# Gated hybrid block of mLSTM and DeltaNet heads with RMS norms

A Trainium2 kernel in Tile, and a series of changes to it. Each change is traced through the code, then its result is given.

The kernel normalises `x`, transposes it into the high and low parts `uh` and `ul`, and multiplies them by split weight pieces that `load_w` brings in through the tags `wr`, `wh` and `wl`. Twelve units in `UNITS` project four DeltaNet streams or eight mLSTM streams each, while generators such as `gates`, `dn_front_k`, `dn_back` and `ml_both` are advanced by `tick()` from inside the projection loops, so the tick count fixes the order in which their code is emitted. PE keeps that order through `manual_schedule`; the other engines may be rearranged, with Tile's tracked accesses and slot releases ordering producers and consumers. Head results go to `h_d` and tanh gates to `tg_d` in DRAM. The last phase multiplies by `w_out`, applies the gates, adds the residual and normalises once more.

## The inputs

The reference program's inputs, by name, type and shape:

~~~text
x: float32 [1, 512, 2048]
norm_w: float32 [1, 2048]
w_in: float32 [1, 2048, 20528]
ml_i_bias: float32 [1, 8]
ml_f_bias: float32 [1, 8]
ml_norm_w: float32 [1, 2048]
dn_conv_w: float32 [1, 4, 6144]
dn_a_log: float32 [1, 16]
dn_dt_bias: float32 [1, 16]
dn_norm_w: float32 [1, 128]
w_out: float32 [1, 4096, 2048]
final_norm_w: float32 [2048]
~~~

## The kernel

This version passes the check below.

~~~python
import math
from contextlib import ExitStack
import concourse.bass as bass
import concourse.tile as tile
from concourse import mybir
from concourse.masks import make_identity
from concourse._compat import with_exitstack
F32 = mybir.dt.float32
F32R = mybir.dt.float32r
AF = mybir.ActivationFunctionType
ALU = mybir.AluOpType
PSUM = mybir.MemoryType.PSUM if hasattr(mybir, "MemoryType") else bass.MemoryType.PSUM
DRAM = bass.MemoryType.DRAM
P = 128
S = 512
NC = S // P
D = 2048
KT = D // P
NB = 256
KP = 2
EPS = 1e-6
CAP = 15.0
MLH, DNH = 8, 16
ML_Q, ML_K, ML_V, ML_O, ML_Z = 0, 1024, 2048, 4096, 6144
ML_I = 8192
DN_Q, DN_K, DN_V, DN_Z = 8208, 10256, 12304, 14352
DN_B = 16400
GATE = 16432
BS = 32
NSYS = 32
UNITS = [("d", 0), ("d", 1), ("m", 0), ("d", 2), ("d", 3), ("m", 1),
         ("d", 4), ("d", 5), ("m", 2), ("d", 6), ("d", 7), ("m", 3)]
@with_exitstack
def hybrid_block(
    ctx: ExitStack,
    tc: tile.TileContext,
    x: bass.AP,
    norm_w: bass.AP,
    w_in: bass.AP,
    ml_i_bias: bass.AP,
    ml_f_bias: bass.AP,
    ml_norm_w: bass.AP,
    dn_conv_w: bass.AP,
    dn_a_log: bass.AP,
    dn_dt_bias: bass.AP,
    dn_norm_w: bass.AP,
    w_out: bass.AP,
    final_norm_w: bass.AP,
    out: bass.AP,
):
    nc = tc.nc
    ctx.enter_context(tc.manual_schedule(engines={mybir.EngineType.PE}))
    V, A, G, T = nc.vector, nc.scalar, nc.gpsimd, nc.tensor
    cp = ctx.enter_context(tc.tile_pool(name="cp", bufs=1))
    wp = ctx.enter_context(tc.tile_pool(name="wp", bufs=4))
    dr = ctx.enter_context(tc.tile_pool(name="dr", bufs=1, space=DRAM))
    rows_d = dr.tile([32, S], F32, tag="rows", name="rows_d")
    h_d = dr.tile([2 * KT, P, S], F32, tag="hd", name="h_d")
    tg_d = dr.tile([NC, P, 2 * D], F32, tag="tgd", name="tg_d")
    ident = cp.tile([P, P], F32, tag="ident", name="ident")
    make_identity(nc, ident)
    ones2 = cp.tile([P, 2], F32, tag="ones2", name="ones2")
    G.memset(ones2, 1.0)
    convc = cp.tile([P, 192], F32, tag="convc", name="convc")
    normc = cp.tile([P, 33], F32, tag="normc", name="normc")
    bia = cp.tile([P, 48], F32, tag="bia", name="bia")
    def load_params(tp, psp):
        nr = tp.tile([33, P], F32, tag="prow", name="nrow")
        nc.scalar.dma_start(nr[0:16, :], norm_w.rearrange("(a p) -> a p", p=P))
        nc.scalar.dma_start(nr[16:32, :], ml_norm_w.rearrange("(a p) -> a p", p=P))
        nc.scalar.dma_start(nr[32:33, :], dn_norm_w.rearrange("(a p) -> a p", p=P))
        cv = dn_conv_w.rearrange("j (a p) -> (j a) p", p=P)
        crs = []
        for i in range(2):
            cr = tp.tile([96, P], F32, tag="crow", name=f"crow{i}", bufs=2)
            nc.scalar.dma_start(cr, cv[i * 96:(i + 1) * 96, :])
            crs.append(cr)
        o = 0
        for ap, n in ((ml_i_bias, MLH), (ml_f_bias, MLH), (dn_a_log, DNH), (dn_dt_bias, DNH)):
            nc.scalar.dma_start(bia[:, o:o + n], ap.partition_broadcast(P))
            o += n
        pt = psp.tile([P, 512], F32, tag="wk", name="pprm")
        T.transpose(pt[:, 0:33], nr, ident[0:33, 0:33])
        for i in range(2):
            T.transpose(pt[:, 64 + 96 * i:160 + 96 * i], crs[i], ident[0:96, 0:96])
        V.tensor_copy(normc[:, 0:16], pt[:, 0:16])
        V.tensor_scalar(out=normc[:, 16:32], in0=pt[:, 16:32], scalar1=0.25, scalar2=None, op0=ALU.mult)
        V.tensor_scalar(out=normc[:, 32:33], in0=pt[:, 32:33], scalar1=0.5, scalar2=None, op0=ALU.mult)
        V.tensor_scalar(out=convc, in0=pt[:, 64:256], scalar1=0.5, scalar2=None, op0=ALU.mult)
    def split_hi(hi, src):
        A.copy(hi, src)
    def split_lo(lo, src, hi):
        V.tensor_tensor(out=lo, in0=src, in1=hi.bitcast(F32), op=ALU.subtract)
    def load_w(ap, nk, ncol):
        with tc.high_priority(offset=4000):
            raw = wp.tile([P, nk, ncol], F32, tag="wr", name="wr")
            hi = wp.tile([P, nk, ncol], F32R, tag="wh", name="wh")
            lo = wp.tile([P, nk, ncol], F32R, tag="wl", name="wl")
            nc.sync.dma_start(raw, ap.rearrange("(k p) n -> p k n", p=P))
            split_hi(hi, raw)
            split_lo(lo, raw, hi)
        return hi, lo
    def win_piece(kt0, col0):
        return load_w(w_in[kt0 * P:(kt0 + KP) * P, col0:col0 + NB], KP, NB)
    clock = {"t": 0}
    active = []
    def start(gen, wait=0):
        active.append([gen, clock["t"] + wait])
    def tick():
        clock["t"] += 1
        for r in list(active):
            if r[1] <= clock["t"]:
                try:
                    r[1] = clock["t"] + (next(r[0]) or 2)
                except StopIteration:
                    active.remove(r)
    ups = ExitStack()
    up = ups.enter_context(tc.tile_pool(name="up", bufs=1, side="right"))
    uh = up.tile([P, KT, S], F32R, tag="uh", name="uh")
    ul = up.tile([P, KT, S], F32R, tag="ul", name="ul")
    pss = ctx.enter_context(ExitStack())
    psj = pss.enter_context(tc.tile_pool(name="psj", bufs=3, space=PSUM))
    psw = pss.enter_context(tc.tile_pool(name="psw", bufs=3, space=PSUM))
    pso = pss.enter_context(tc.tile_pool(name="pso", bufs=2, space=PSUM))
    def proj_cm(col0, before=None):
        ps = [psj.tile([P, S], F32, tag="pj", name="pj") for _ in range(2)]
        for kt0 in range(0, KT, KP):
            hi, lo = win_piece(kt0, col0)
            if before is not None:
                before(kt0)
            for j in range(2):
                for k in range(KP):
                    kt = kt0 + k
                    wsl = slice(j * P, (j + 1) * P)
                    T.matmul(ps[j], hi[:, k, wsl], uh[:, kt, :], start=(kt == 0), stop=False)
                    T.matmul(ps[j], hi[:, k, wsl], ul[:, kt, :], start=False, stop=False)
                    T.matmul(ps[j], lo[:, k, wsl], uh[:, kt, :], start=False, stop=(kt == KT - 1))
                tick()
        return ps
    def proj_tm(col0):
        ps = [psj.tile([P, 2, NB], F32, tag="pj", name="pjt") for _ in range(2)]
        for kt0 in range(0, KT, KP):
            hi, lo = win_piece(kt0, col0)
            for c in range(NC):
                for k in range(KP):
                    kt = kt0 + k
                    o = ps[c // 2][:, c % 2, :]
                    tsl = slice(c * P, (c + 1) * P)
                    T.matmul(o, uh[:, kt, tsl], hi[:, k, :], start=(kt == 0 and c % 2 == 0), stop=False,
                             skip_group_check=True)
                    T.matmul(o, uh[:, kt, tsl], lo[:, k, :], start=False, stop=False, skip_group_check=True)
                    T.matmul(o, ul[:, kt, tsl], hi[:, k, :], start=False, stop=(kt == KT - 1),
                             skip_group_check=True)
                if c % 2:
                    tick()
        return ps
    p0s = ExitStack()
    p0 = p0s.enter_context(tc.tile_pool(name="p0", bufs=1))
    xts = []
    for c in range(NC):
        xt = p0.tile([P, D], F32, tag=f"x{c}", name=f"xt{c}")
        nc.sync.dma_start(xt, x[c * P:(c + 1) * P, :])
        xts.append(xt)
    load_params(p0, psw)
    ss = p0.tile([P, NC], F32, tag="ss", name="ss")
    rs = p0.tile([P, NC], F32, tag="rs", name="rs")
    mhalf = cp.tile([P, NC], F32, tag="mhalf", name="mhalf")
    G.memset(mhalf, -0.5)
    half = cp.tile([P, 2, NC], F32, tag="half", name="half")
    G.memset(half, 0.5)
    for c in range(NC):
        jk = p0.tile([P, D], F32, tag="jk", name="jk", bufs=1)
        A.activation(jk, xts[c], AF.Square, accum_out=ss[:, c:c + 1])
        V.tensor_scalar(out=rs[:, c:c + 1], in0=ss[:, c:c + 1], scalar1=1.0 / D, scalar2=EPS,
                        op0=ALU.mult, op1=ALU.add)
        G.tensor_tensor(out=rs[:, c:c + 1], in0=rs[:, c:c + 1], in1=mhalf[:, c:c + 1], op=ALU.pow)
        V.tensor_scalar(out=xts[c], in0=xts[c], scalar1=rs[:, c:c + 1], scalar2=None, op0=ALU.mult)
    def make_u(kt):
        pool, tg = ((psw, "wk"), (pso, "o"))[kt % 2]
        pt = pool.tile([P, S], F32, tag=tg, name="put")
        for c in range(NC):
            T.transpose(pt[:, c * P:(c + 1) * P], xts[c][:, kt * P:(kt + 1) * P], ident)
        A.activation(uh[:, kt, :], pt, AF.Copy, scale=normc[:, kt:kt + 1])
        V.scalar_tensor_tensor(out=ul[:, kt, :], in0=pt, scalar=normc[:, kt:kt + 1],
                               in1=uh[:, kt, :].bitcast(F32), op0=ALU.mult, op1=ALU.subtract)
    for kt in range(KT):
        make_u(kt)
    p0s.close()
    wks = ExitStack()
    wk = wks.enter_context(tc.tile_pool(name="wkp", bufs=2))
    acol = cp.tile([P, NC, MLH], F32, tag="acol", name="acol")
    emcol = cp.tile([P, NC, MLH], F32, tag="emcol", name="emcol")
    ngam = cp.tile([P, NC, DNH], F32, tag="ngam", name="ngam")
    negeg = cp.tile([P, NC, DNH], F32, tag="negeg", name="negeg")
    beta = cp.tile([P, NC, DNH], F32, tag="beta", name="beta")
    def gates():
        wg = wk.tile([P, KT, 48], F32, tag="aq", name="wg", bufs=4)
        wgh = wk.tile([P, KT, 48], F32R, tag="aq", name="wgh", bufs=4)
        wgl = wk.tile([P, KT, 48], F32R, tag="aq", name="wgl", bufs=4)
        nc.scalar.dma_start(wg[:, :, 0:16], w_in[:, ML_I:ML_I + 16].rearrange("(k p) n -> p k n", p=P))
        nc.scalar.dma_start(wg[:, :, 16:48], w_in[:, DN_B:DN_B + 32].rearrange("(k p) n -> p k n", p=P))
        split_hi(wgh, wg)
        split_lo(wgl, wg, wgh)
        yield 1
        pgt = psw.tile([P, NC, 48], F32, tag="wk", name="pgt")
        for c in range(NC):
            tsl = slice(c * P, (c + 1) * P)
            for kt in range(KT):
                T.matmul(pgt[:, c, :], uh[:, kt, tsl], wgh[:, kt, :], start=(kt == 0), stop=False)
                T.matmul(pgt[:, c, :], uh[:, kt, tsl], wgl[:, kt, :], start=False, stop=False)
                T.matmul(pgt[:, c, :], ul[:, kt, tsl], wgh[:, kt, :], start=False, stop=(kt == KT - 1))
        sml = wk.tile([P, 10, NC, 24], F32, tag="big", name="sml", bufs=3)
        gt = wk.tile([P, NC, 48], F32, tag="big", name="gt", bufs=3)
        V.tensor_copy(gt, pgt)
        tb = sml[:, 0, :, 0:16]
        A.activation(tb, gt[:, :, 16:32], AF.Tanh, scale=0.5)
        V.tensor_scalar(out=beta, in0=tb, scalar1=0.5, scalar2=0.5, op0=ALU.mult, op1=ALU.add)
        cf = sml[:, 1, :, 0:16]
        V.tensor_tensor(out=cf, in0=gt[:, :, 0:16], in1=bia[:, 0:16].unsqueeze(1).to_broadcast([P, NC, 16]), op=ALU.add)
        A.activation(cf, cf, AF.Tanh, scale=1.0 / CAP)
        y, e, z, z2, sr, sp = (sml[:, i] for i in range(2, 8))
        V.tensor_scalar(out=y[:, :, 0:8], in0=cf[:, :, 8:16], scalar1=-CAP, scalar2=None, op0=ALU.mult)
        V.tensor_tensor(out=y[:, :, 8:24], in0=gt[:, :, 32:48], in1=bia[:, 32:48].unsqueeze(1).to_broadcast([P, NC, 16]), op=ALU.add)
        V.tensor_scalar(out=cf[:, :, 0:8], in0=cf[:, :, 0:8], scalar1=CAP, scalar2=None, op0=ALU.mult)
        V.scalar_tensor_tensor(out=e, in0=y, scalar=-1.0, in1=y, op0=ALU.mult, op1=ALU.max)
        A.activation(e, e, AF.Exp, scale=-1.0)
        V.tensor_scalar(out=z, in0=e, scalar1=2.0, scalar2=None, op0=ALU.add)
        V.reciprocal(z, z)
        V.tensor_tensor(out=z, in0=z, in1=e, op=ALU.mult)
        V.tensor_tensor(out=z2, in0=z, in1=z, op=ALU.mult)
        V.tensor_scalar(out=sr, in0=z2, scalar1=2.0 / 17.0, scalar2=2.0 / 15.0, op0=ALU.mult, op1=ALU.add)
        for n in (13, 11, 9, 7, 5, 3, 1):
            V.tensor_tensor(out=sr, in0=sr, in1=z2, op=ALU.mult)
            V.tensor_scalar(out=sr, in0=sr, scalar1=2.0 / n, scalar2=None, op0=ALU.add)
        V.tensor_tensor(out=sr, in0=sr, in1=z, op=ALU.mult)
        V.scalar_tensor_tensor(out=sp, in0=y, scalar=0.0, in1=sr, op0=ALU.max, op1=ALU.add)
        V.tensor_scalar(out=sp[:, :, 0:8], in0=sp[:, :, 0:8], scalar1=-1.0, scalar2=None, op0=ALU.mult)
        ea = sml[:, 8, 0, 0:16]
        A.activation(ea, bia[:, 16:32], AF.Exp)
        V.scalar_tensor_tensor(out=sp[:, :, 8:24], in0=sp[:, :, 8:24], scalar=-1.0,
                               in1=ea.unsqueeze(1).to_broadcast([P, NC, 16]), op0=ALU.mult, op1=ALU.mult)
        yield 10
        pri = psw.tile([P, S], F32, tag="wk", name="pri")
        prf = psw.tile([P, S], F32, tag="wk", name="prf")
        prg = pso.tile([P, S], F32, tag="o", name="prg")
        for c in range(NC):
            tsl = slice(c * P, (c + 1) * P)
            T.transpose(pri[0:MLH, tsl], cf[:, c, 0:8], ident)
            T.transpose(prf[0:MLH, tsl], sp[:, c, 0:8], ident)
            T.transpose(prg[0:DNH, tsl], sp[:, c, 8:24], ident)
        def row(n, name, tag="g"):
            return wk.tile([n, S], F32, tag=tag, name=name, bufs=2 if tag in ("ke", "dm") else 4)
        ir, fr, gr = row(MLH, "ir"), row(MLH, "fr"), row(DNH, "gr", "dm")
        A.copy(ir, pri[0:MLH, :])
        V.tensor_copy(fr, prf[0:MLH, :])
        V.tensor_copy(gr, prg[0:DNH, :])
        msk = row(DNH, "msk", "ke")
        G.memset(msk, 1.0)
        G.memset(msk.rearrange("p (c t) -> p c t", t=P)[:, :, 0:1], 0.0)
        br, mr, gam = row(MLH, "br"), row(MLH, "mr"), row(DNH, "gam", "dm")
        V.tensor_tensor_scan(out=gam, data0=msk, data1=gr, initial=0.0, op0=ALU.mult, op1=ALU.add)
        nc.scalar.dma_start(rows_d[16:32, :], gam)
        V.tensor_tensor_scan(out=br, data0=msk[0:MLH, :], data1=fr, initial=0.0, op0=ALU.mult, op1=ALU.add)
        V.tensor_tensor_scan(out=mr, data0=fr, data1=ir, initial=0.0, op0=ALU.add, op1=ALU.max)
        nr, iw, ar, er = row(MLH, "nr", "ke"), row(MLH, "iw", "vn"), row(MLH, "ar", "vn"), row(MLH, "er", "vn")
        V.tensor_tensor(out=nr, in0=br, in1=mr, op=ALU.subtract)
        V.tensor_tensor(out=ar, in0=ir, in1=br, op=ALU.subtract)
        A.activation(er, mr, AF.Exp, scale=-1.0)
        A.activation(iw[:, 0:P], nr[:, 0:P], AF.Exp)
        for c in range(1, NC):
            A.activation(iw[:, c * P:(c + 1) * P], nr[:, c * P:(c + 1) * P], AF.Exp, bias=mr[:, c * P - 1:c * P])
        nc.scalar.dma_start(rows_d[0:8, :], nr)
        nc.scalar.dma_start(rows_d[8:16, :], iw)
        yield 6
        pc = psw.tile([P, NC, 32], F32, tag="wk", name="pc")
        for c in range(NC):
            tsl = slice(c * P, (c + 1) * P)
            T.transpose(pc[:, c, 16:32], gam[:, tsl], ident[0:DNH, 0:DNH])
            T.transpose(pc[:, c, 0:8], ar[:, tsl], ident[0:MLH, 0:MLH])
            T.transpose(pc[:, c, 8:16], er[:, tsl], ident[0:MLH, 0:MLH])
        A.activation(negeg, pc[:, :, 16:32], AF.Exp)
        V.tensor_scalar(out=ngam, in0=pc[:, :, 16:32], scalar1=-1.0, scalar2=None, op0=ALU.mult)
        V.tensor_scalar(out=negeg, in0=negeg, scalar1=-1.0, scalar2=None, op0=ALU.mult)
        V.tensor_copy(acol, pc[:, :, 0:8])
        V.tensor_copy(emcol, pc[:, :, 8:16])
    NYP, NTB = 3, 2
    yps, tbs, tas = [], [], []
    for i in range(NYP):
        t = wk.tile([P, S + 3], F32, tag=f"yp{i}", name=f"yp{i}", bufs=1)
        G.memset(t[:, 0:3], 0.0)
        yps.append(t)
    for i in range(NTB):
        t = wk.tile([P, NC, P], F32, tag=f"tb{i}", name=f"tb{i}", bufs=1)
        G.memset(t, 0.0)
        tbs.append(t)
        t = wk.tile([64, NC, 64], F32, tag=f"ta{i}", name=f"ta{i}", bufs=1)
        G.memset(t, 0.0)
        tas.append(t)
    cnt = {"yp": 0, "tb": 0}
    def row_bcast(r, name):
        t = wk.tile([P, NC, P], F32, tag="rb", name=name, bufs=3)
        G.dma_start(t.rearrange("p c t -> p (c t)"), rows_d[r, :].partition_broadcast(P))
        return t
    def bc(col, n):
        return col.unsqueeze(2).to_broadcast([P, NC, n])
    def conv_silu(ps, ct, dst):
        yp = yps[cnt["yp"] % NYP]
        cnt["yp"] += 1
        A.copy(yp[:, 3:S + 3], ps)
        V.tensor_scalar(out=dst, in0=yp[:, 3:S + 3], scalar1=convc[:, 144 + ct:145 + ct], scalar2=None, op0=ALU.mult)
        for j in (2, 1, 0):
            V.scalar_tensor_tensor(out=dst, in0=yp[:, j:j + S], scalar=convc[:, 48 * j + ct:48 * j + ct + 1], in1=dst,
                                   op0=ALU.mult, op1=ALU.add)
        th = wk.tile([P, S], F32, tag="th", name="th", bufs=3)
        A.activation(th, dst, AF.Tanh)
        V.scalar_tensor_tensor(out=dst, in0=th, scalar=1.0, in1=dst, op0=ALU.add, op1=ALU.mult)
    def silu2(ps, dst):
        th = wk.tile([P, S], F32, tag="th", name="thz", bufs=3)
        A.copy(dst, ps)
        A.activation(th, ps, AF.Tanh, scale=0.5)
        V.scalar_tensor_tensor(out=dst, in0=th, scalar=1.0, in1=dst, op0=ALU.add, op1=ALU.mult)
    def token_norms(kq, which, u, key):
        sqs = []
        for j in range(2):
            sq = wk.tile([P, S], F32, tag="th", name="sq", bufs=3)
            A.activation(sq, kq[j][:, which, :], AF.Square)
            sqs.append(sq)
        yield 5
        pn = psw.tile([P, 2, NC, 2], F32, tag="wk", name="pn")
        for j in range(2):
            for c in range(NC):
                T.matmul(pn[:, j, c, :], sqs[j][:, c * P:(c + 1) * P], ones2, start=True, stop=True)
        u[key] = pn[:, :, :, 0]
    def dn_front_k(hs, kq, u):
        for j in range(2):
            h = hs[j]
            rb = row_bcast(16 + h, "gb")
            dm = wk.tile([P, NC, P], F32, tag="dm", name="dm")
            G.affine_select(out=dm, in_=rb, pattern=[[0, NC], [1, P]], channel_multiplier=-1, base=0,
                            compare_op=ALU.is_ge, fill=-1e30)
            A.activation(rb, rb, AF.Exp)
            ge = wk.tile([P, NC], F32, tag="ge", name="ge", bufs=4)
            V.tensor_copy(ge, rb[:, :, P - 1])
            for c in range(NC):
                A.activation(dm[:, c, :], dm[:, c, :], AF.Exp, bias=ngam[:, c, h:h + 1])
            u["dm"].append((dm, rb, ge))
        yield from token_norms(kq, 0, u, "k2")
        nk = wk.tile([P, 2, NC], F32, tag="nk", name="nk")
        cs = wk.tile([P, 2, NC], F32, tag="cs", name="cs")
        V.tensor_scalar(out=nk, in0=u["k2"], scalar1=EPS, scalar2=None, op0=ALU.add)
        V.reciprocal(cs, nk)
        for j in range(2):
            V.tensor_tensor(out=cs[:, j, :], in0=cs[:, j, :], in1=beta[:, :, hs[j]], op=ALU.mult)
        u["nk"] = nk
        for j in range(2):
            dm, eg, ge = u["dm"][j]
            G.tensor_tensor(out=dm, in0=dm, in1=bc(cs[:, j, :], P), op=ALU.mult)
            kec = wk.tile([P, NC], F32, tag="kec", name="kec", bufs=4)
            G.tensor_copy(kec, dm[:, :, P - 1])
            u["kec"].append(kec)
        G.tensor_tensor(out=nk, in0=nk, in1=half, op=ALU.pow)
        yield 3
        ld = dr.tile([2 * NC, 4, BS, BS], F32, tag="ld", name="ld", bufs=2)
        for j in range(2):
            aq = wk.tile([P, NC, 2, P], F32, tag="aq", name="aq", bufs=4)
            u["aq"].append(aq)
            pk = psw.tile([P, NC, P], F32, tag="wk", name="pk")
            for c in range(NC):
                tsl = slice(c * P, (c + 1) * P)
                T.matmul(pk[:, c, :], kq[j][:, 0, tsl], kq[j][:, 0, tsl], start=True, stop=True)
            V.tensor_tensor(out=aq[:, :, 0, :], in0=pk, in1=u["dm"][j][0], op=ALU.mult)
            for b in range(4):
                bs = slice(b * BS, (b + 1) * BS)
                G.dma_start(ld[j * NC:(j + 1) * NC, b, :, :].rearrange("c s t -> s c t"), aq[bs, :, 0, bs])
            yield 1
        ls = wk.tile([NSYS, BS, BS], F32, tag="big", name="ls", bufs=3)
        G.dma_start(ls, ld.rearrange("g b s t -> (g b) s t"))
        xi = wk.tile([NSYS, BS, BS], F32, tag="big", name="xi", bufs=3)
        xif = xi.rearrange("p t m -> p (t m)")
        G.memset(xif, 0.0)
        G.memset(xif[:, 0:BS * BS:BS + 1], 1.0)
        yield 4
        for i in range(BS - 1):
            n, m = BS - 1 - i, i + 1
            tmp = wk.tile([NSYS, 256], F32, tag="tmp", name="tmp")
            tv = tmp[:, 0:n * m].rearrange("p (a b) -> p a b", b=m)
            V.tensor_tensor(out=tv, in0=ls[:, i, i + 1:BS].unsqueeze(2).to_broadcast([NSYS, n, m]),
                            in1=xi[:, i, 0:m].unsqueeze(1).to_broadcast([NSYS, n, m]), op=ALU.mult)
            V.tensor_tensor(out=xi[:, i + 1:BS, 0:m], in0=xi[:, i + 1:BS, 0:m], in1=tv, op=ALU.subtract)
            if i % 2:
                yield 1
        xt = wk.tile([NSYS, BS, BS], F32, tag="big", name="xt", bufs=3)
        G.tensor_copy(xt, xi.rearrange("p t m -> p m t"))
        xd = dr.tile([2, 2 * NC, P, BS], F32, tag="xd", name="xd", bufs=2)
        G.dma_start(xd[0].rearrange("g (b t) m -> (g b) t m", t=BS), xi)
        G.dma_start(xd[1].rearrange("g (b t) m -> (g b) t m", t=BS), xt)
        tn = wk.tile([P, 2 * NC, BS], F32, tag="tn", name="tn", bufs=1)
        tt = wk.tile([P, 2 * NC, BS], F32, tag="tt", name="tt", bufs=1)
        G.dma_start(tn, xd[0].rearrange("g p m -> p g m"))
        G.dma_start(tt, xd[1].rearrange("g p m -> p g m"))
        u.update(tn=tn, tt=tt)
    def dn_front_q(hs, kq, u):
        yield from token_norms(kq, 1, u, "q2")
        qe = wk.tile([P, 2, NC], F32, tag="qe", name="qe")
        V.tensor_scalar(out=qe, in0=u["q2"], scalar1=EPS, scalar2=EPS * P, op0=ALU.add, op1=ALU.mult)
        u["qe"] = qe
        for j in range(2):
            pk = psw.tile([P, NC, P], F32, tag="wk", name="pqk")
            for c in range(NC):
                tsl = slice(c * P, (c + 1) * P)
                T.matmul(pk[:, c, :], kq[j][:, 0, tsl], kq[j][:, 1, tsl], start=True, stop=True)
            dm, eg, ge = u["dm"][j]
            V.tensor_tensor(out=u["aq"][j][:, :, 1, :], in0=pk, in1=dm, op=ALU.mult)
            qt = kq[j][:, 1, :].rearrange("p (c t) -> p c t", t=P)
            G.tensor_tensor(out=qt, in0=qt, in1=eg, op=ALU.mult)
            u["qt"].append(qt)
            yield 1
    def dn_back(j, hs, kq, u):
        h = hs[j]
        aq, qt, kec, ge = u["aq"][j], u["qt"][j], u["kec"][j], u["dm"][j][2]
        nk, qe = u["nk"], u["qe"]
        pk = psw.tile([P, NC, P], F32, tag="wk", name="pkt")
        for c in range(NC):
            T.transpose(pk[:, c, :], kq[j][:, 0, c * P:(c + 1) * P], ident)
        ke = wk.tile([P, NC, P], F32, tag="ke", name="ke")
        V.tensor_tensor(out=ke, in0=pk, in1=bc(kec, P), op=ALU.mult)
        yield 1
        pv = psw.tile([P, NC, P], F32, tag="wk", name="pvt")
        for c in range(NC):
            T.transpose(pv[:, c, :], u["vt"][j][:, c * P:(c + 1) * P], ident)
        vn = wk.tile([P, NC, P], F32, tag="vn", name="vn", bufs=4)
        V.tensor_tensor(out=vn, in0=pv, in1=bc(nk[:, j, :], P), op=ALU.mult)
        yield 1
        tnj, ttj = u["tn"][:, j * NC:(j + 1) * NC, :], u["tt"][:, j * NC:(j + 1) * NC, :]
        tb = tbs[cnt["tb"] % NTB]
        ta = tas[cnt["tb"] % NTB]
        cnt["tb"] += 1
        for b in range(4):
            bs = slice(b * BS, (b + 1) * BS)
            G.tensor_copy(tb[bs, :, bs], ttj[bs])
        for b in range(2):
            bs = slice(b * BS, (b + 1) * BS)
            G.tensor_copy(ta[bs, :, bs], tnj[bs])
        p1 = psw.tile([P, NC, BS], F32, tag="wk", name="p1")
        for q in range(2):
            a0, a1 = slice(64 * q, 64 * q + 32), slice(64 * q + 32, 64 * q + 64)
            for c in range(NC):
                T.matmul(p1[a1, c, :], aq[a0, c, 0, a1], tnj[a0, c, :], start=True, stop=True)
        s1 = wk.tile([P, NC, BS], F32, tag="s1", name="s1")
        for q in range(2):
            a1 = slice(64 * q + 32, 64 * q + 64)
            A.mul(s1[a1], p1[a1], -1.0)
        yield 2
        p2 = psw.tile([P, 2, NC, BS], F32, tag="wk", name="p2")
        for c in range(NC):
            for q in range(2):
                a0, a1 = slice(64 * q, 64 * q + 32), slice(64 * q + 32, 64 * q + 64)
                T.matmul(p2[a0, 0, c, :], s1[a1, c, :], ttj[a1, c, :], start=True, stop=True)
            T.matmul(p2[32:64, 1, c, :], ttj[32:64, c, :], s1[32:64, c, :], start=True, stop=True)
        for q in range(2):
            a0, a1 = slice(64 * q, 64 * q + 32), slice(64 * q + 32, 64 * q + 64)
            A.copy(tb[a0, :, a1], p2[a0, 0])
        V.tensor_copy(ta[32:64, :, 0:32], p2[32:64, 1])
        yield 2
        p3 = psw.tile([P, NC, 64], F32, tag="wk", name="p3")
        for c in range(NC):
            T.matmul(p3[64:128, c, :], aq[0:64, c, 0, 64:128], ta[:, c, :], start=True, stop=True)
        s3 = wk.tile([P, NC, 64], F32, tag="s3", name="s3")
        A.mul(s3[64:128], p3[64:128], -1.0)
        yield 2
        p4 = psw.tile([P, NC, 64], F32, tag="wk", name="p4")
        for c in range(NC):
            T.matmul(p4[0:64, c, :], s3[64:128, c, :], tb[64:128, c, 64:128], start=True, stop=True)
        V.tensor_copy(tb[0:64, :, 64:128], p4[0:64])
        yield 2
        po = pso.tile([P, NC, P], F32, tag="o", name="po")
        ssq = wk.tile([P, NC], F32, tag="ssq", name="ssq")
        st = None
        for c in range(NC):
            tsl = slice(c * P, (c + 1) * P)
            if st is None:
                r = vn[:, c, :]
            else:
                pr = psw.tile([P, P], F32, tag="wk", name="pr")
                T.matmul(pr, kq[j][:, 0, tsl], st, start=True, stop=True)
                r = wk.tile([P, P], F32, tag="r", name="r")
                V.scalar_tensor_tensor(out=r, in0=pr, scalar=negeg[:, c, h:h + 1], in1=vn[:, c, :],
                                       op0=ALU.mult, op1=ALU.add)
                T.matmul(po[:, c, :], qt[:, c, :], st, start=True, stop=False)
                yield 2
            pw = psw.tile([P, P], F32, tag="wk", name="pw")
            T.matmul(pw, tb[:, c, :], r, start=True, stop=True)
            w = wk.tile([P, P], F32, tag="w", name="w")
            A.copy(w, pw)
            yield 2
            if c < NC - 1:
                pst = psw.tile([P, P], F32, tag="wk", name="pst")
                T.matmul(pst, ke[:, c, :], w, start=True, stop=True)
                sn = wk.tile([P, P], F32, tag="st", name="st", bufs=4)
                if st is None:
                    V.tensor_copy(sn, pst)
                else:
                    V.scalar_tensor_tensor(out=sn, in0=st, scalar=ge[:, c:c + 1], in1=pst,
                                           op0=ALU.mult, op1=ALU.add)
            T.matmul(po[:, c, :], aq[:, c, 1, :], w, start=(st is None), stop=True)
            if c < NC - 1:
                st = sn
                yield 2
        jk = wk.tile([P, P], F32, tag="jk", name="jk", bufs=1)
        for c in range(NC):
            A.activation(jk, po[:, c, :], AF.Square, accum_out=ssq[:, c:c + 1])
        V.scalar_tensor_tensor(out=ssq, in0=ssq, scalar=1.0 / P, in1=qe[:, j, :], op0=ALU.mult, op1=ALU.add)
        rsd = wk.tile([P, NC], F32, tag="rsd", name="rsd")
        G.tensor_tensor(out=rsd, in0=ssq, in1=mhalf, op=ALU.pow)
        os_ = wk.tile([P, NC, P], F32, tag="os", name="os")
        V.tensor_tensor(out=os_, in0=po, in1=bc(rsd, P), op=ALU.mult)
        yield 5
        pt = psw.tile([P, S], F32, tag="wk", name="pot")
        for c in range(NC):
            T.transpose(pt[:, c * P:(c + 1) * P], os_[:, c, :], ident)
        ht = u["g"][j]
        V.scalar_tensor_tensor(out=ht, in0=pt, scalar=normc[:, 32:33], in1=ht, op0=ALU.mult, op1=ALU.mult)
        G.dma_start(h_d[KT + h], ht)
    def dn_unit(p):
        hs = (2 * p, 2 * p + 1)
        dcol = p * NB
        u = {"aq": [], "qt": [], "kec": [], "vt": [], "g": [], "dm": []}
        kq = [wk.tile([P, 2, S], F32, tag="kq", name=f"kq{h}", bufs=4) for h in hs]
        ps = proj_cm(DN_K + dcol)
        for j in range(2):
            conv_silu(ps[j], 16 + hs[j], kq[j][:, 0, :])
        start(dn_front_k(hs, kq, u), 6 if p == 0 else 0)
        ps = proj_cm(DN_Q + dcol)
        for j in range(2):
            conv_silu(ps[j], hs[j], kq[j][:, 1, :])
        start(dn_front_q(hs, kq, u))
        ps = proj_cm(DN_V + dcol)
        for j in range(2):
            vt = wk.tile([P, S], F32, tag="vn", name="vt", bufs=4)
            conv_silu(ps[j], 32 + hs[j], vt)
            u["vt"].append(vt)
        ps = proj_cm(DN_Z + dcol)
        for j in range(2):
            g = wk.tile([P, S], F32, tag="g", name="gz", bufs=4)
            silu2(ps[j], g)
            u["g"].append(g)
        start(dn_back(0, hs, kq, u), 4)
        start(dn_back(1, hs, kq, u), 5)
    def ml_rec(j, hs, kq, u):
        h = hs[j]
        v1 = u["v1"][j]
        kT, qT = kq[j][:, 0, :], kq[j][:, 1, :]
        em, iwb = u["em"][j]
        psc = psw.tile([P, NC, P], F32, tag="wk", name="psc")
        for c in range(NC):
            tsl = slice(c * P, (c + 1) * P)
            T.matmul(psc[:, c, :], kT[:, tsl], qT[:, tsl], start=True, stop=True)
        qi = qT.rearrange("p (c t) -> p c t", t=P)
        G.tensor_tensor(out=qi, in0=qi, in1=iwb, op=ALU.mult)
        w = wk.tile([P, NC, P], F32, tag="vn", name="wm", bufs=4)
        V.tensor_tensor(out=w, in0=psc, in1=em, op=ALU.mult)
        yield 1
        pk = psw.tile([P, NC, P], F32, tag="wk", name="mpk")
        for c in range(NC):
            T.transpose(pk[:, c, :], kT[:, c * P:(c + 1) * P], ident)
        kw = wk.tile([P, NC, P], F32, tag="ke", name="kw")
        V.tensor_tensor(out=kw, in0=pk, in1=em[:, :, P - 1:P].to_broadcast([P, NC, P]), op=ALU.mult)
        yield 2
        hm = [wk.tile([P, NC, P], F32, tag="os", name="hm") for _ in range(2)]
        c1 = None
        for c in range(NC):
            pn = pso.tile([P, NB + 1], F32, tag="o", name="pnum")
            T.matmul(pn, w[:, c, :], v1[:, c, :], start=True, stop=(c1 is None))
            if c1 is not None:
                T.matmul(pn, qi[:, c, :], c1, start=False, stop=True)
            yield 1
            if c < NC - 1:
                pcs = psw.tile([P, NB + 1], F32, tag="wk", name="pcs")
                T.matmul(pcs, kw[:, c, :], v1[:, c, :], start=True, stop=True)
                cn = wk.tile([P, NB + 1], F32, tag="c1", name="c1")
                if c1 is None:
                    V.tensor_copy(cn, pcs)
                else:
                    V.scalar_tensor_tensor(out=cn, in0=c1, scalar=iwb[:, c, P - 1:P], in1=pcs,
                                           op0=ALU.mult, op1=ALU.add)
                c1 = cn
            jk = wk.tile([P, NB], F32, tag="jk", name="mjk", bufs=1)
            sm = wk.tile([P, 4], F32, tag="sm", name="sm", bufs=4)
            A.activation(jk, pn[:, 0:NB], AF.Square, accum_out=sm[:, 0:1])
            V.tensor_copy(sm[:, 1:2], pn[:, NB:NB + 1])
            V.scalar_tensor_tensor(out=sm[:, 2:3], in0=sm[:, 1:2], scalar=-1.0, in1=sm[:, 1:2],
                                   op0=ALU.mult, op1=ALU.max)
            V.tensor_tensor(out=sm[:, 2:3], in0=sm[:, 2:3], in1=emcol[:, c, h:h + 1], op=ALU.max)
            V.scalar_tensor_tensor(out=sm[:, 2:3], in0=sm[:, 2:3], scalar=EPS, in1=sm[:, 2:3],
                                   op0=ALU.mult, op1=ALU.mult)
            V.scalar_tensor_tensor(out=sm[:, 2:3], in0=sm[:, 0:1], scalar=1.0 / NB, in1=sm[:, 2:3],
                                   op0=ALU.mult, op1=ALU.add)
            G.tensor_tensor(out=sm[:, 3:4], in0=sm[:, 2:3], in1=mhalf[:, 0:1], op=ALU.pow)
            for i in range(2):
                V.tensor_scalar(out=hm[i][:, c, :], in0=pn[:, i * P:(i + 1) * P], scalar1=sm[:, 3:4],
                                scalar2=None, op0=ALU.mult)
            yield 4 if c < NC - 1 else 7
        u["hm"][j] = hm
    def ml_fin(j, hs, u):
        h = hs[j]
        hm = u["hm"][j]
        for i in range(2):
            pt = psw.tile([P, S], F32, tag="wk", name="mpt")
            for c in range(NC):
                T.transpose(pt[:, c * P:(c + 1) * P], hm[i][:, c, :], ident)
            kt = 2 * h + i
            ht = u["g"][j][i]
            V.scalar_tensor_tensor(out=ht, in0=pt, scalar=normc[:, 16 + kt:17 + kt], in1=ht,
                                   op0=ALU.mult, op1=ALU.mult)
            G.dma_start(h_d[kt], ht)
            yield 2
    def ml_both(hs, kq, u):
        for j in range(2):
            yield from ml_rec(j, hs, kq, u)
            yield from ml_fin(j, hs, u)
    def ml_unit(p):
        hs = (2 * p, 2 * p + 1)
        qcol, vcol = p * NB, 2 * p * NB
        u = {"v1": [], "em": [], "g": [], "hm": {}}
        kq = [wk.tile([P, 2, S], F32, tag="kq", name=f"mkq{h}", bufs=4) for h in hs]
        ps = proj_cm(ML_Q + qcol)
        for j in range(2):
            A.mul(kq[j][:, 1, :], ps[j], float(P) ** -0.5)
        ps = proj_cm(ML_K + qcol)
        for j in range(2):
            A.copy(kq[j][:, 0, :], ps[j])
        for j in range(2):
            g = [wk.tile([P, S], F32, tag="g", name="mg", bufs=4) for _ in range(2)]
            ps = proj_cm(ML_Z + vcol + j * NB)
            for i in range(2):
                silu2(ps[i], g[i])
            ps = proj_cm(ML_O + vcol + j * NB)
            for i in range(2):
                th = wk.tile([P, S], F32, tag="th", name="tho", bufs=3)
                A.activation(th, ps[i], AF.Tanh, scale=0.5)
                V.scalar_tensor_tensor(out=g[i], in0=th, scalar=1.0, in1=g[i], op0=ALU.add, op1=ALU.mult)
            u["g"].append(g)
        for j in range(2):
            ps = proj_tm(ML_V + vcol + j * NB)
            v1 = wk.tile([P, NC, NB + 1], F32, tag="aq", name="v1", bufs=4)
            G.memset(v1[:, :, NB:NB + 1], 1.0)
            for i in range(2):
                A.copy(v1[:, 2 * i:2 * i + 2, 0:NB], ps[i])
            u["v1"].append(v1)
            h = hs[j]
            rb = row_bcast(h, "nrb")
            iwb = row_bcast(8 + h, "iwb")
            em = wk.tile([P, NC, P], F32, tag="dm", name="em")
            G.affine_select(out=em, in_=rb, pattern=[[0, NC], [1, P]], channel_multiplier=-1, base=0,
                            compare_op=ALU.is_ge, fill=-1e30)
            for c in range(NC):
                A.activation(em[:, c, :], em[:, c, :], AF.Exp, bias=acol[:, c, h:h + 1])
            u["em"].append((em, iwb))
        start(ml_both(hs, kq, u), 5)
    start(gates())
    for kind, p in UNITS:
        (dn_unit if kind == "d" else ml_unit)(p)
    hh, hl = {}, {}
    def load_h(pool, base):
        hh[base] = pool.tile([P, KT, S], F32R, tag="hh", name=f"hh{base}")
        hl[base] = pool.tile([P, KT, S], F32R, tag="hl", name=f"hl{base}")
        for k in range(KT):
            raw = wp.tile([P, S], F32, tag="wr", name="hr")
            nc.sync.dma_start(raw, h_d[base + k])
            split_hi(hh[base][:, k, :], raw)
            split_lo(hl[base][:, k, :], raw, hh[base][:, k, :])
            yield 2
    h1s = ctx.enter_context(ExitStack())
    closed = False
    for b in range(2 * D // NB):
        ps = proj_tm(GATE + b * NB)
        for i in range(2):
            tg = wp.tile([P, 2, NB], F32, tag="tg", name="tgs", bufs=3)
            A.activation(tg, ps[i], AF.Tanh, scale=0.5)
            G.dma_start(tg_d[2 * i:2 * i + 2, :, b * NB:(b + 1) * NB].rearrange("c p n -> p c n"), tg)
        if not active and not closed:
            closed = True
            wks.close()
            h1p = h1s.enter_context(tc.tile_pool(name="h1p", bufs=1))
            start(load_h(h1p, 0))
            bp = h1s.enter_context(tc.tile_pool(name="bp", bufs=1))
            hf = bp.tile([P, NC, D], F32, tag="hf", name="hf")
            for c in range(NC):
                G.dma_start(hf[:, c, :], x[c * P:(c + 1) * P, :])
    while active:
        tick()
    ups.close()
    h2p = h1s.enter_context(tc.tile_pool(name="h2p", bufs=1, side="right"))
    ssf = bp.tile([P, NC, 4], F32, tag="ssf", name="ssf")
    NO = 512
    banks = (((psj, "pj"),) * 3 + ((psw, "wk"),), ((psw, "wk"),) * 2 + ((pso, "o"),) * 2)
    start(load_h(h2p, KT))
    for nb in range(D // NO):
        nsl = slice(nb * NO, (nb + 1) * NO)
        for br in range(2):
            base = br * KT
            ps = [pool.tile([P, NO], F32, tag=t, name="py") for pool, t in banks[br]]
            for kt in range(KT):
                hi, lo = load_w(w_out[(base + kt) * P:(base + kt + 1) * P, nsl], 1, NO)
                for c in range(NC):
                    tsl = slice(c * P, (c + 1) * P)
                    T.matmul(ps[c], hh[base][:, kt, tsl], hi[:, 0, :], start=(kt == 0), stop=False)
                    T.matmul(ps[c], hh[base][:, kt, tsl], lo[:, 0, :], start=False, stop=False)
                    T.matmul(ps[c], hl[base][:, kt, tsl], hi[:, 0, :], start=False, stop=(kt == KT - 1))
                    if c % 2:
                        tick()
            for c in range(NC):
                tg = wp.tile([P, NO], F32, tag="tg", name="tgl", bufs=3)
                G.dma_start(tg, tg_d[c, :, br * D + nb * NO:br * D + (nb + 1) * NO])
                V.scalar_tensor_tensor(out=tg, in0=tg, scalar=1.0, in1=ps[c], op0=ALU.add, op1=ALU.mult)
                V.scalar_tensor_tensor(out=hf[:, c, nsl], in0=tg, scalar=0.5, in1=hf[:, c, nsl],
                                       op0=ALU.mult, op1=ALU.add)
                if br == 1:
                    jk = wp.tile([P, NO], F32, tag="tg", name="fjk", bufs=3)
                    A.activation(jk, hf[:, c, nsl], AF.Square, accum_out=ssf[:, c, nb:nb + 1])
    fw = []
    for nb in range(D // NO):
        f = wp.tile([P, NO], F32, tag=("wr", "wh", "wl", "wr")[nb], name=f"fw{nb}")
        nc.sync.dma_start(f, final_norm_w[nb * NO:(nb + 1) * NO].partition_broadcast(P))
        fw.append(f)
    rf = bp.tile([P, NC], F32, tag="rf", name="rf")
    for c in range(NC):
        V.reduce_sum(out=rf[:, c:c + 1], in_=ssf[:, c, :], axis=mybir.AxisListType.X)
        V.tensor_scalar(out=rf[:, c:c + 1], in0=rf[:, c:c + 1], scalar1=1.0 / D, scalar2=EPS,
                        op0=ALU.mult, op1=ALU.add)
        G.tensor_tensor(out=rf[:, c:c + 1], in0=rf[:, c:c + 1], in1=mhalf[:, 0:1], op=ALU.pow)
        for nb in range(D // NO):
            nsl = slice(nb * NO, (nb + 1) * NO)
            V.scalar_tensor_tensor(out=hf[:, c, nsl], in0=hf[:, c, nsl], scalar=rf[:, c:c + 1], in1=fw[nb],
                                   op0=ALU.mult, op1=ALU.mult)
        nc.sync.dma_start(out[c * P:(c + 1) * P, :], hf[:, c, :])
_INS = ["x", "norm_w", "w_in", "ml_i_bias", "ml_f_bias", "ml_norm_w", "dn_conv_w",
        "dn_a_log", "dn_dt_bias", "dn_norm_w", "w_out", "final_norm_w"]
def kernel(**inputs):
    import numpy as _np
    import concourse.bacc as _bacc
    from concourse.bass_utils import run_bass_kernel_spmd as _run
    nc = _bacc.Bacc("TRN2", target_bir_lowering=False, num_devices=1)
    arrays, args = {}, []
    for name in _INS:
        a = _np.ascontiguousarray(inputs[name])
        if name != "final_norm_w":
            a = a.reshape(a.shape[1:])
        arrays[f"in_{name}_dram"] = a
        args.append(nc.dram_tensor(f"in_{name}_dram", a.shape, mybir.dt.from_np(a.dtype), kind="ExternalInput").ap())
    out = nc.dram_tensor("out_0_dram", (S, D), F32, kind="ExternalOutput").ap()
    with tile.TileContext(nc) as tc:
        hybrid_block(tc, *args, out)
    r = _run(nc, [arrays], core_ids=[0])
    return r.results[0]["out_0_dram"].reshape(1, S, D)
~~~

## The check

Each version is built for the chip and then run in the instruction-level simulator with its race detector on. The run must end, and the outputs must be finite and agree with the reference within bounds. A version can fail by a data race (a PSUM bank conflict among them), a semaphore race, a deadlock, NaN or inf, wrong values, a read of memory that it has not written, or a refusal by the build. The simulator fills memory that was never written with NaN and refuses most reads of bytes that still belong to an earlier tile. Tile gives a tile its slot at its first write; tiles of one tag take their slots in the order in which the code first writes them, while other ready work may be reordered; a deadlock over slots is found when the kernel is built.

## Change 1, to the kernel above

~~~diff
--- before.py
+++ after.py
@@ -387,8 +387,6 @@
             V.tensor_tensor(out=tv, in0=ls[:, i, i + 1:BS].unsqueeze(2).to_broadcast([NSYS, n, m]),
                             in1=xi[:, i, 0:m].unsqueeze(1).to_broadcast([NSYS, n, m]), op=ALU.mult)
             V.tensor_tensor(out=xi[:, i + 1:BS, 0:m], in0=xi[:, i + 1:BS, 0:m], in1=tv, op=ALU.subtract)
-            if i % 2:
-                yield 1
         xt = wk.tile([NSYS, BS, BS], F32, tag="big", name="xt", bufs=3)
         G.tensor_copy(xt, xi.rearrange("p t m -> p m t"))
         xd = dr.tile([2, 2 * NC, P, BS], F32, tag="xd", name="xd", bufs=2)
~~~

The change removes the `yield 1` after every second step of the substitution loop in `dn_front_k`, so all its steps are emitted within one tick. Two things are to be checked: whether each update of `xi` stays ordered between the `tmp` product it subtracts and the next step's read, and whether `dn_back`'s reads of `tn` and `tt` are emitted before the next unit's `dn_front_k` writes those one-slot tags.

Step `i` writes `tv` from `ls` and `xi`, subtracts `tv` from `xi[:, i + 1:BS, 0:m]`, and step `i + 1` reads row `i + 1` of `xi`. The yield emitted no instruction, so the code order of these DVE operations is unchanged. The Trainium skill's page "VectorE: DVE Perf Modes" says that consecutive issue does not make a same-engine read-after-write safe; here Tile takes the waits from the tracked accesses to `tmp` and `xi`. The 31 products share 2 `tmp` slots, and the product of step `i + 2` waits for its slot only on the subtraction of step `i`, emitted before it.

Let a unit begin at tick s. After unit 0, `dn_front_k` first runs at s+17, and its remaining yields of 5, 3, 1, 1 and 4 bring the writes of `tn` and `tt` to s+31, 15 ticks sooner than with the loop's yields. The preceding adjacent unit's two `dn_back` generators begin at s+4 and s+5 and make their last reads, the `p2` matmuls, at s+8 and s+9. An mLSTM unit between them adds 128 ticks. Every old read is therefore emitted before the new write, and the single slots are released.

Verdict: it passes the check.

Result: the version passed the check.

## Change 2, to the kernel above

~~~diff
--- before.py
+++ after.py
@@ -18,6 +18,9 @@
 KT = D // P
 NB = 256
 KP = 2
+NO = 512
+NRAW, NSPL = 4, 4
+RAHEAD, SAHEAD = 4, 2
 EPS = 1e-6
 CAP = 15.0
 MLH, DNH = 8, 16
@@ -49,7 +52,7 @@
     out: bass.AP,
 ):
     nc = tc.nc
-    ctx.enter_context(tc.manual_schedule(engines={mybir.EngineType.PE}))
+    ctx.enter_context(tc.manual_schedule(engines={mybir.EngineType.PE, mybir.EngineType.DVE, mybir.EngineType.Activation, mybir.EngineType.Pool}))
     V, A, G, T = nc.vector, nc.scalar, nc.gpsimd, nc.tensor
     cp = ctx.enter_context(tc.tile_pool(name="cp", bufs=1))
     wp = ctx.enter_context(tc.tile_pool(name="wp", bufs=4))
@@ -91,17 +94,44 @@
         A.copy(hi, src)
     def split_lo(lo, src, hi):
         V.tensor_tensor(out=lo, in0=src, in1=hi.bitcast(F32), op=ALU.subtract)
-    def load_w(ap, nk, ncol):
-        with tc.high_priority(offset=4000):
-            raw = wp.tile([P, nk, ncol], F32, tag="wr", name="wr")
-            hi = wp.tile([P, nk, ncol], F32R, tag="wh", name="wh")
-            lo = wp.tile([P, nk, ncol], F32R, tag="wl", name="wl")
-            nc.sync.dma_start(raw, ap.rearrange("(k p) n -> p k n", p=P))
-            split_hi(hi, raw)
-            split_lo(lo, raw, hi)
-        return hi, lo
-    def win_piece(kt0, col0):
-        return load_w(w_in[kt0 * P:(kt0 + KP) * P, col0:col0 + NB], KP, NB)
+    plan = []
+    for kind, p in UNITS:
+        if kind == "d":
+            cols = [b + p * NB for b in (DN_K, DN_Q, DN_V, DN_Z)]
+        else:
+            c0 = 2 * p * NB
+            cols = [ML_Q + p * NB, ML_K + p * NB, ML_Z + c0, ML_O + c0, ML_Z + c0 + NB, ML_O + c0 + NB,
+                    ML_V + c0, ML_V + c0 + NB]
+        plan += [("i", c, k) for c in cols for k in range(0, KT, KP)]
+    plan += [("i", GATE + b * NB, k) for b in range(2 * D // NB) for k in range(0, KT, KP)]
+    plan += [("o", nb * NO, br * KT + k) for nb in range(D // NO) for br in range(2) for k in range(KT)]
+    raws, parts = [], []
+    used = [0]
+    def load_raw():
+        kind, c, k = plan[len(raws)]
+        if kind == "i":
+            src, nk, n = w_in[k * P:(k + KP) * P, c:c + NB], KP, NB
+        else:
+            src, nk, n = w_out[k * P:(k + 1) * P, c:c + NO], 1, NO
+        raw = wp.tile([P, nk, n], F32, tag="wr", name="wr", bufs=NRAW)
+        nc.sync.dma_start(raw, src.rearrange("(k p) n -> p k n", p=P))
+        raws.append((raw, nk, n))
+    def split_next():
+        raw, nk, n = raws[len(parts)]
+        hi = wp.tile([P, nk, n], F32R, tag="wh", name="wh", bufs=NSPL)
+        lo = wp.tile([P, nk, n], F32R, tag="wl", name="wl", bufs=NSPL)
+        split_hi(hi, raw)
+        split_lo(lo, raw, hi)
+        parts.append((hi, lo))
+    def next_w(kind, c, k):
+        i = used[0]
+        assert plan[i] == (kind, c, k)
+        used[0] += 1
+        while len(raws) < min(len(plan), i + RAHEAD + 1):
+            load_raw()
+        while len(parts) < min(len(plan), i + SAHEAD + 1):
+            split_next()
+        return parts[i]
     clock = {"t": 0}
     active = []
     def start(gen, wait=0):
@@ -125,7 +155,7 @@
     def proj_cm(col0, before=None):
         ps = [psj.tile([P, S], F32, tag="pj", name="pj") for _ in range(2)]
         for kt0 in range(0, KT, KP):
-            hi, lo = win_piece(kt0, col0)
+            hi, lo = next_w("i", col0, kt0)
             if before is not None:
                 before(kt0)
             for j in range(2):
@@ -140,7 +170,7 @@
     def proj_tm(col0):
         ps = [psj.tile([P, 2, NB], F32, tag="pj", name="pjt") for _ in range(2)]
         for kt0 in range(0, KT, KP):
-            hi, lo = win_piece(kt0, col0)
+            hi, lo = next_w("i", col0, kt0)
             for c in range(NC):
                 for k in range(KP):
                     kt = kt0 + k
@@ -692,7 +722,6 @@
     ups.close()
     h2p = h1s.enter_context(tc.tile_pool(name="h2p", bufs=1, side="right"))
     ssf = bp.tile([P, NC, 4], F32, tag="ssf", name="ssf")
-    NO = 512
     banks = (((psj, "pj"),) * 3 + ((psw, "wk"),), ((psw, "wk"),) * 2 + ((pso, "o"),) * 2)
     start(load_h(h2p, KT))
     for nb in range(D // NO):
@@ -701,7 +730,7 @@
             base = br * KT
             ps = [pool.tile([P, NO], F32, tag=t, name="py") for pool, t in banks[br]]
             for kt in range(KT):
-                hi, lo = load_w(w_out[(base + kt) * P:(base + kt + 1) * P, nsl], 1, NO)
+                hi, lo = next_w("o", nb * NO, base + kt)
                 for c in range(NC):
                     tsl = slice(c * P, (c + 1) * P)
                     T.matmul(ps[c], hh[base][:, kt, tsl], hi[:, 0, :], start=(kt == 0), stop=False)
~~~

The change puts DVE, Activation and Pool under `manual_schedule` beside PE, and replaces `load_w` with a planned lookahead of raw loads and splits. Two things are to be checked: whether every first write into a `dm` or `rb` slot waits only on reads that the in-order engines can reach, and whether the `wr` slots shared with `load_h` are freed by splits that need no later load.

Unit `("m", 0)` ends at tick 256. `ml_both` starts at 261, the DVE update of `cn` at `c == 2`, the last read of the first `iwb`, comes at 275, and `ml_rec(1)` begins at 291. The next unit's `dn_front_k` runs at 273 and fills a `gb` for each head.

Tag `rb` has 3 slots: two hold the `iwb` tiles, and the first `gb` takes the third and keeps it until `dn_front_q`. The second `gb` load therefore needs the first `iwb` released. DVE is now in code order, and `V.tensor_copy(ge, rb[:, :, P - 1])` for `j = 1`, from tick 273, stands in front of the read at 275. That copy needs the second `gb`, so the circle is closed. The second `dm` would wait likewise on `em`, read from 291 on.

Before `load_h` runs, and from its third call on, `next_w` for piece i loads raw i+4 into the slot of raw i, split two calls earlier, and `load_h` splits each `hr` right after its load, so `wr` makes no circle itself. But the splits run on Activation and DVE, both stuck at `j = 1`: four unsplit raws hold all 4 slots, and the next load waits too.

Verdict: it deadlocks.

Result: the version deadlocked.

~~~text
DeadlockException: Deadlock detected!
Tile gb_4493 (needed by I-4494, InstDMACopy from kernel.py::332) is waiting for a slot of tag 'rb' of pool 'wkp' (bufs=3); all of that tag's slots are held by gb_4480, iwb_3982, iwb_4240.
Tile wr_4592 (needed by I-4593, InstDMACopy from kernel.py::117) is waiting for a slot of tag 'wr' (without tag= or offset=, a tile's tag is its name) of pool 'wp' (bufs=4); all of that tag's slots are held by wr_4432, wr_4468, wr_4519, wr_4552.
If the tiles on a line above must be live at the same time, raise bufs= for their tag or give some of them another tag.
  line 781, in kernel: with tile.TileContext(nc) as tc:
~~~

## Change 3, to the kernel above

~~~diff
--- before.py
+++ after.py
@@ -529,7 +529,19 @@
         ps = proj_cm(DN_K + dcol)
         for j in range(2):
             conv_silu(ps[j], 16 + hs[j], kq[j][:, 0, :])
-        start(dn_front_k(hs, kq, u), 6 if p == 0 else 0)
+        for j in range(2):
+            h = hs[j]
+            rb = row_bcast(16 + h, "gb")
+            dm = wk.tile([P, NC, P], F32, tag="dm", name="dm")
+            G.affine_select(out=dm, in_=rb, pattern=[[0, NC], [1, P]], channel_multiplier=-1, base=0,
+                            compare_op=ALU.is_ge, fill=-1e30)
+            A.activation(rb, rb, AF.Exp)
+            ge = wk.tile([P, NC], F32, tag="ge", name="ge", bufs=4)
+            V.tensor_copy(ge, rb[:, :, P - 1])
+            for c in range(NC):
+                A.activation(dm[:, c, :], dm[:, c, :], AF.Exp, bias=ngam[:, c, h:h + 1])
+            u["dm"].append((dm, rb, ge))
+        start(dn_front_k(hs, kq, u))
         ps = proj_cm(DN_Q + dcol)
         for j in range(2):
             conv_silu(ps[j], hs[j], kq[j][:, 1, :])
~~~

The change adds to `dn_unit` a copy of the decay block that opens `dn_front_k`, and starts `dn_front_k` without the first unit's wait of 6. Two things are to be checked: whether the two `dm` slots can serve every tile that `dn_unit` and `dn_front_k` append to `u["dm"]`, and whether `gates` has emitted its write of `ngam` before the block in `dn_unit` reads it.

Pool `wkp` gives tag `dm` 2 slots. `dn_unit` appends two tuples to `u["dm"]`, and `dn_front_k`, which keeps its own block, appends two more. Every use is `u["dm"][j]` with `j` 0 or 1, so only the tiles from `dn_unit` are read through it. Those reads need nothing from entries 2 and 3, and DVE, Activation and Pool are outside `manual_schedule`, so a write waiting for a slot does not hold the reads back. Entries 2 and 3 take the slots after them, and this place holds.

`gates` starts at tick 0 and yields 1, 10 and 6, so its parts are emitted at ticks 1, 2, 12 and 18. The part at 12 stores `rows_d`; only the part at 18 has `V.tensor_scalar(out=ngam, ...)`. `proj_cm` ticks inside its `j` loop, 2 × 8 = 16 times, so unit 0's new block is emitted at tick 16.

Its `row_bcast` finds stored rows, but `bias=ngam[:, c, h:h + 1]` precedes the only write by two ticks. Tile then orders that write after this read. Without the wait of 6, the block inside `dn_front_k` also comes too early, at 17. The `Exp` reads bytes of `ngam` that nothing has written.

Verdict: it reads memory that it has not written, or goes out of bounds.

Result: the version read memory that it had not written, or went out of bounds.

~~~text
RuntimeError: Attempt to read data for sbuf tensor ngam_267 (id: 30) accessed memory that's uninitialized
~~~
